# A change to a kernel

A Trainium2 kernel in raw Bass. Each change is traced through the code before it is run; then its result is given, and at the end why.

## The inputs

From the reference program:

~~~python
D_MODEL = 1024
BATCH = 1
SEQ = 1024
DEPTH = 1
N_META = 16
RWKV_HEADS = 8
HEAD_SIZE = 64
RWKV_WIDTH = RWKV_HEADS * HEAD_SIZE
CONV_GROUPS = 8
CONV_WIDTH = D_MODEL // 2
CONV_K = 3
DECAY_LORA = 64
AAA_LORA = 64
GATE_LORA = 128
N_EXPERTS = 32
TOP_K = 4
D_FF = D_MODEL
SWIGLU_ALPHA = 1.702
SWIGLU_LIMIT = 7.0
MOE_BLOCK = 128
NORM_EPS = 1e-5
LNX_EPS = 64e-5
IN_COLS = 3 * RWKV_WIDTH + 3 * CONV_WIDTH + 2 * D_MODEL
kernel_name = "hybrid_rwkv7_shortconv_moe_block"
_drawn_inputs = setup_inputs
def setup_inputs(seed: int = 0) -> dict:
    key = jax.random.key(seed)
    ks = iter(jax.random.split(key, 48))
    f32 = jnp.float32
    R, C, D = RWKV_WIDTH, CONV_WIDTH, D_MODEL
    def nrm(shape, scale):
        return scale * jax.random.normal(next(ks), shape, f32)
    def uni(shape):
        return jax.random.uniform(next(ks), shape, f32, 0.2, 0.8)
    n = jnp.arange(R, dtype=f32) / (R - 1)
    w0_base = (-6.5 + 5.0 * n ** 0.85)[None, :]
    return {
        "x": nrm((BATCH, SEQ, D), 1.0),
        "meta_tokens": nrm((N_META, D), 1.0),
        "ln1_g": 1.0 + nrm((DEPTH, D), 0.01),
        "w_in": nrm((DEPTH, D, IN_COLS), D ** -0.5),
        "mu_r": uni((DEPTH, R)),
        "mu_k": uni((DEPTH, R)),
        "mu_v": uni((DEPTH, R)),
        "mu_w": uni((DEPTH, D)),
        "mu_a": uni((DEPTH, D)),
        "mu_g": uni((DEPTH, D)),
        "w0": w0_base + nrm((DEPTH, R), 0.1),
        "w_w1": nrm((DEPTH, D, DECAY_LORA), D ** -0.5),
        "w_w2": nrm((DEPTH, DECAY_LORA, R), 0.1 * DECAY_LORA ** -0.5),
        "a0": nrm((DEPTH, R), 0.1),
        "w_a1": nrm((DEPTH, D, AAA_LORA), D ** -0.5),
        "w_a2": nrm((DEPTH, AAA_LORA, R), AAA_LORA ** -0.5),
        "w_g1": nrm((DEPTH, D, GATE_LORA), D ** -0.5),
        "w_g2": nrm((DEPTH, GATE_LORA, R), GATE_LORA ** -0.5),
        "k_k": 0.85 + nrm((DEPTH, R), 0.05),
        "k_a": 1.0 + nrm((DEPTH, R), 0.05),
        "r_k": nrm((DEPTH, R), 0.1),
        "lnx_g": 1.0 + nrm((DEPTH, R), 0.01),
        "lnx_b": nrm((DEPTH, R), 0.01),
        "w_o_rwkv": nrm((DEPTH, R, D), R ** -0.5),
        "conv_w": nrm((DEPTH, CONV_K, C), CONV_K ** -0.5),
        "w_o_conv": nrm((DEPTH, C, D), C ** -0.5),
        "w_o": nrm((DEPTH, D, D), D ** -0.5),
        "ln2_g": 1.0 + nrm((DEPTH, D), 0.01),
        "w_router": nrm((DEPTH, D, N_EXPERTS), D ** -0.5),
        "b_router": nrm((DEPTH, N_EXPERTS), 0.01),
        "w_e_gate": nrm((DEPTH, N_EXPERTS, D, D_FF), D ** -0.5),
        "b_e_gate": nrm((DEPTH, N_EXPERTS, D_FF), 0.01),
        "w_e_up": nrm((DEPTH, N_EXPERTS, D, D_FF), D ** -0.5),
        "b_e_up": nrm((DEPTH, N_EXPERTS, D_FF), 0.01),
        "w_e_down": nrm((DEPTH, N_EXPERTS, D_FF, D), D_FF ** -0.5),
        "b_e_down": nrm((DEPTH, N_EXPERTS, D), 0.01),
        "lnf_g": 1.0 + nrm((D,), 0.01),
    }
def setup_inputs(seed=0):
    import zlib
    import numpy as np
    out = dict(_drawn_inputs(seed))
    spreads = {}
    factors = {'mu_w': 8.0,
     'w_w1': 6.143,
     'w_w2': 4.264,
     'lnx_g': 13.944,
     'lnx_b': 13.353,
     'b_e_gate': 23.103,
     'b_e_up': 29.151,
     'b_e_down': 53.166,
     'lnf_g': 154.469,
     'ln2_g': 3.18,
     'b_router': 2.936}
    for name, (base, spread) in spreads.items():
        noise = np.random.default_rng([zlib.crc32(name.encode()), seed]).standard_normal(out[name].shape)
        drawn = base * np.exp(spread * noise) if base else spread * noise
        out[name] = jnp.asarray(drawn.astype(out[name].dtype))
    for name, factor in factors.items():
        out[name] = (out[name] * factor).astype(out[name].dtype)
    return out
~~~

## The kernel

This version passes the check below. Parts that the changes do not touch are left out, as marked.

~~~python
from contextlib import ExitStack
import concourse.bass as bass
from concourse import mybir
class Plan:
    def __init__(self, nc, at):
        self.nc, self.at = nc, at
    def __call__(self, name, shape, dt=mybir.dt.float32):
        size = 4
        for n in shape[1:]:
            size *= n
        t = self.nc.alloc_sbuf_tensor_at(name, shape, dt, offset=self.at)
        self.at += (size + 31) // 32 * 32
        return t[(slice(None),) * len(shape)]
def mixing_program(nc, ctx, a, bank, keep, shared):
    f32 = mybir.dt.float32
    f32r = mybir.dt.float32r
    u32 = mybir.dt.uint32
    ALU = mybir.AluOpType
    ACT = mybir.ActivationFunctionType
    AX = mybir.AxisListType
    D = 1024
    META = 16
    TOK = 1040
    NT = 10
    TP = TOK // NT
    KT = D // 128
    RW = 512
    NJ = RW // 128
    HS = 64
    NCH = 4
    CH = TOK // NCH
    NU = 2 * NT
    NB = NU // 4
    LEVELS = 7
    EPS = 1e-5
    LNX_EPS = 64e-5
    DECAY = 0.6065306597126334
    def sem(name):
        return ctx.enter_context(nc.semaphore(name))
# ... lines 40 to 43 left out
    START = shared['start']
    wk = Plan(nc, START)
    AT = wk("AT", [TP, NU, 4, TP])
# ... lines 47 to 53 left out
    X = wk("X", [TP, NU, 128])
# ... lines 55 to 57 left out
    S = wk("S", [128, NT + 1, HS])
    U = Plan(nc, START + 4 * NU * 4 * TP)("U", [TP, NU, HS])
# ... lines 60 to 107 left out
    mask4 = com("mask4", [TP, 4, TP])
    mlev = com("mlev", [TP, LEVELS, 128])
    m0t = mlev[:, 0, :]
    id2 = com("id2", [128, HS])
# ... lines 112 to 134 left out
    WO_EARLY = 6
# ... lines 136 to 145 left out
    def wo_raw(q):
        return wo_early[:, q, :] if q < WO_EARLY else wo_late[:, q - WO_EARLY, :]
    def wo_lo(q):
        return wo_early_lo[:, q, :] if q < WO_EARLY else wo_late_lo[:, q - WO_EARLY, :]
    shared.update(mT=mT, wo_hi=wo_hi, wo_raw=wo_raw, wo_lo=wo_lo, m_hi=m_hi, m_lo=m_lo, WO_EARLY=WO_EARLY,
                  after_hi=wk.at + 4 * KT * D, after_wo=wo.at, rt_end=early_at)
    VEC = {}
# ... lines 153 to 158 left out
    JV = {name: i for i, name in enumerate(('mu_r', 'mu_k', 'mu_v', 'w0', 'a0', 'k_k', 'k_a', 'r_k', 'lnx_g', 'lnx_b'))}
    def pj(name):
        return vj[:, JV[name]:JV[name] + 1]
    TA = 'bkav'
    Y_BANK = (0, 1, 7)
    PE_J = ([('z', c) for c in range(NCH)] + [('p', 'r', 0), ('p', 'r', 1)] + [('n', c) for c in range(NCH)]
            + [('p', 'r', 2), ('p', 'r', 3)] + [('p', 'v', c) for c in range(NCH)] + [('t', x, g) for x in TA for g in range(3)]
            + [('A', u) for u in range(NU)])
    STEPS = [(l, b) for l in range(1, LEVELS) for b in range(NB)]
    XA_AFTER = (1, 3, 4)
    for i in range(len(STEPS) + 2):
        if i < len(STEPS):
            PE_J.append(('P',) + STEPS[i])
        if 1 <= i <= len(STEPS):
            PE_J.append(('D',) + STEPS[i - 1])
        if i >= 2 and STEPS[i - 2][0] == LEVELS - 2:
            PE_J.append(('X',) + STEPS[i - 2])
        if i in XA_AFTER:
            PE_J.append(('xa', XA_AFTER.index(i)))
# ... lines 178 to 182 left out
    ACT_J = ([('p', 'k', c) for c in range(NCH)] + [(x, c) for c in range(NCH) for x in 'za'] + ['sq', 'E1', 'E2', 'E0', ('p', 'r', 0), ('p', 'r', 1)]
             + [('n', c) for c in range(NCH)] + [('p', 'r', 2), ('p', 'r', 3), ('p', 'v', 0), ('p', 'v', 1)]
             + [('p', 'v', 2), ('p', 'v', 3)] + [('t', x, g) for x in TA for g in range(3)]
             + [('xa', g) for g in range(3)] + [('T', LEVELS - 2, b) for b in range(NB)]
             + [('xc', g) for g in range(3)] + [('xb', g) for g in range(5)]
             + [('y', g) for g in range(3)] + [('ysq', c) for c in range(NCH)] + [('var', c) for c in range(NCH)])
    DVE_J = (['k_d', 'k', 'kkr'] + [('cs', c) for c in range(NT)]
             + ['csx', 'km', 'kmod', 'nmax', 'nrec', 'kk', 'at', 'ba', 'bh', 'kh', 'pc', 'r_d', 'r', 'rkb', 'rt', 'v_d', 'v']
             + [x for u in range(NU) for x in [('A', u)] + ([('T', 0, (u - 11) // 4)] if u in (11, 15) else [])])
    for i in range(len(STEPS) + 1):
        if i < len(STEPS):
            DVE_J.append(('P',) + STEPS[i])
        if i + 2 < NB:
            DVE_J.append(('T', 0, i + 2))
        if i >= 1:
            DVE_J.append(('R',) + STEPS[i - 1])
            if STEPS[i - 1][0] < LEVELS - 2:
                DVE_J.append(('T',) + STEPS[i - 1])
    DVE_J += ([('m', g) for g in range(2)] + [('nn', g) for g in range(2)] + ['S0'] + [('S', c) for c in range(NT)]
              + [('u', g, h) for g in range(2) for h in range(2)] + [('bo', c) for c in range(NCH)]
              + [('yc', c) for c in range(NCH)] + ['yrec', 'yn', 'yaff', 'ysum'] + [('yg', c) for c in range(NCH)])
    POOL_J = ['w2', 'wg2', 'vj', 'rows', 'cols'] + [(x, b) for b in range(NB) for x in ('M0', 'R0')]
    class Order:
        def __init__(self, sem, labels):
            self.sem, self.labels, self.next = sem, {x: i for i, x in enumerate(labels)}, 0
            assert len(self.labels) == len(labels)
        def done(self, eng, label, j, passed=None):
            eng.wait_ge(self.sem, j * len(self.labels) + self.labels[label] + 1)
            if passed is not None:
                eng.sem_inc(passed, 1)
        def mark(self, ins, label):
            assert self.labels[label] == self.next, label
            self.next = (self.next + 1) % len(self.labels)
            ins.then_inc(self.sem, 1)
    pe_j = Order(sem("pe_j"), PE_J)
    act_j = Order(sem("act_j"), ACT_J)
    dve_j = Order(sem("dve_j"), DVE_J)
# ... lines 220 to 260 left out
    def cols(w, c0, n=128):
        return w[:, bass.ds(c0, n)].rearrange("(k p) c -> p k c", p=128)
    def x_tile(t):
        if t == 0:
            return [((0, META), a['meta_tokens']), ((META, TP), a['x'][0:TP - META, :])]
        return [((0, TP), a['x'][TP * t - META:TP * (t + 1) - META, :])]
# ... lines 267 to 274 left out
        def load(i, c0):
            sp.dma_start(ring[:, i, :, :], cols(w_in, c0)).then_inc(ring_in[i], 16)
# ... lines 277 to 302 left out
        def load_gate(d, into, arrived, i):
            if i < 2:
                sp.dma_start(into[:, i, :, :], cols(w_in, d * 128 + 6 * RW + D * i)).then_inc(arrived[i], 16)
            else:
                sp.dma_start(into[:, 2, 0:4, :], cols(a['w_o_rwkv'], d * 128)).then_inc(arrived[2], 16)
                sp.dma_start(into[:, 2, 4:8, :], cols(a['w_o_conv'], d * 128)).then_inc(arrived[2], 16)
        def load_gates(d, into, arrived):
            for i in range(3):
                load_gate(d, into, arrived, i)
# ... lines 312 to 329 left out
    def on_gpsimd(pool):
        n = [0]
        def step(ins):
            n[0] += 1
            ins.then_inc(pool_c, 1)
            pool.wait_ge(pool_c, n[0])
        def select(out, op, base, pattern, cm, fill):
            step(nc.gpsimd.affine_select(out=out, in_=out, compare_op=op, fill=fill, base=base, pattern=pattern,
                                         channel_multiplier=cm))
# ... lines 339 to 353 left out
        select(m0t, ALU.is_gt, 0, [[0, 64], [1, 2]], 0, 0.0)
        for l in range(1, LEVELS - 1):
            b = 2 << l
            h = b // 2
# ... lines 358 to 375 left out
        def own_columns(c0):
            pool_j.mark(nc.gpsimd.tensor_copy(w2j[:, :], w2[:, c0]), 'w2')
            pool_j.mark(nc.gpsimd.tensor_copy(wg2j[:, :], wg2[:, c0]), 'wg2')
        own_columns(slice(0, 128))
        with pool.Fori(0, NJ) as j:
# ... lines 381 to 387 left out
            pool_j.done(pool, 'cols', j, pool_passed)
            for b in range(NB):
                dve_j.done(pool, ('A', 4 * b + 3), j, pool_passed)
                part = slice(4 * b, 4 * b + 4)
                pool_j.mark(nc.gpsimd.tensor_tensor(Tm[:, part, :], AT[:, part, 0, :], m0t[:, 0:TP].unsqueeze(1).to_broadcast([TP, 4, TP]),
                                                    ALU.mult), ('M0', b))
                pool_j.done(pool, ('M0', b), j, pool_passed)
# ... lines 395 to 398 left out
    def evac_groups():
        return ((0, 4), (4, 8), (8, 10))
    def on_scalar(act):
        for t in range(NT):
            act.wait_ge(x_got[t], 16 * len(x_tile(t)))
            if t:
                act.wait_ge(sq0_done, t)
# ... lines 406 to 420 left out
        with act.Fori(0, NJ) as j:
            def project_out(x, c, bk):
                act_j.mark(nc.scalar.activation(pb[:, 'rkv'.index(x), 2 + CH * c:2 + CH * (c + 1)], bank[bk][:, 0:CH], ACT.Copy),
                           ('p', x, c))
# ... lines 425 to 464 left out
            for g, (g0, g1) in enumerate(((0, 8), (8, 16), (16, 20))):
                pe_j.done(act, ('xa', g), j)
                act_j.mark(nc.scalar.activation(X[:, g0:g1, HS:128], bank[g % 2][0:TP, 0:HS * (g1 - g0)].rearrange(
                    "p (u n) -> p u n", n=HS), ACT.Copy), ('xa', g))
            for b in range(NB):
                pe_j.done(act, ('X', LEVELS - 2, b), j)
                act_j.mark(nc.scalar.activation(Tm[:, 4 * b:4 * b + 4, :], bank[6 + b % 2][0:TP, 0:4 * TP].rearrange(
                    "p (u n) -> p u n", n=TP), ACT.Copy), ('T', LEVELS - 2, b))
            for g, (g0, g1) in enumerate(evac_groups()):
                pe_j.done(act, ('xc', g), j)
# ... lines 475 to 491 left out
        def tokens_hi(c):
            nc.scalar.activation(xm_hi[:, :, CH * c:CH * (c + 1)], xnT[:, :, CH * c:CH * (c + 1)], ACT.Copy
                                 ).then_inc(xm_hi_done, 1)
        def weights_hi(i, arrived):
            act.wait_ge(ring_in[i], arrived)
            nc.scalar.activation(ring_hi[:, i, :, :], ring[:, i, :, :], ACT.Copy).then_inc(ring_hi_done, 1)
        def weights2_hi(i, arrived):
            act.wait_ge(ring2_in[i], arrived)
            nc.scalar.activation(ring2_hi[i][:, :, :], ring2[:, i, :, :], ACT.Copy).then_inc(ring2_hi_done, 1)
# ... lines 501 to 534 left out
    def on_vector(dve):
        def xnT_copy(t):
            dve.wait_ge(xnT_ps, t + 1)
            for h in range(2):
                nc.vector.tensor_tensor(xnT[:, 4 * h:4 * h + 4, TP * t:TP * (t + 1)],
                                        bank[2 * (t % 2) + h][:, 0:4 * TP].rearrange("p (k t) -> p k t", k=4),
                                        vec[:, VEC['ln1_g'] + 4 * h:VEC['ln1_g'] + 4 * h + 4].unsqueeze(2).to_broadcast(
                                            [128, 4, TP]), ALU.mult).then_inc(xnT_done, 1)
# ... lines 543 to 574 left out
        def tt(label, out, a_, b_, op):
            dve_j.mark(nc.vector.tensor_tensor(out, a_, b_, op), label)
        def stt(label, out, in0, s, in1, op0, op1):
            dve_j.mark(nc.vector.scalar_tensor_tensor(out=out, in0=in0, scalar=s, in1=in1, op0=op0, op1=op1), label)
        def chunks(x):
            return x.rearrange("p (c t) -> p c t", t=TP)
        with dve.Fori(0, NJ) as j:
            nc.vector.memset(pb[:, :, 0:2], 0.0).then_inc(pbz, 1)
            dve.wait_ge(pbz, j + 1)
            def shift_mix(x, dst):
                i = 'rkv'.index(x)
                act_j.done(dve, ('p', x, NCH - 1), j)
                tt(x + '_d', dst[:, :], pb[:, i, 1:TOK + 1], pb[:, i, 2:TOK + 2], ALU.subtract)
                dve_j.done(dve, x + '_d', j)
                stt(x, dst[:, :], dst[:, :], pj('mu_' + x), pb[:, i, 2:TOK + 2], ALU.mult, ALU.add)
# ... lines 590 to 622 left out
            def transpose_blocks(l, b):
                if l == 0:
                    pool_j.done(dve, ('R0', b), j)
                else:
                    dve_j.done(dve, ('R', l, b), j)
                dve_j.mark(nc.vector.transpose(Tw[:, 4 * b:4 * b + 4, :].rearrange("p u n -> p (u n)"),
                                               Rw[:, 4 * b:4 * b + 4, :].rearrange("p u n -> p (u n)")), ('T', l, b))
            for u in range(NU):
                pe_j.done(dve, ('A', u), j)
                if u == 0:
                    dve_j.done(dve, 'v', j)
                tt(('A', u), AT[:, u, :, :], bank[4 + u % 4][0:TP, 0:4 * TP].rearrange("p (m t) -> p m t", m=4), mask4[:, :, :],
                   ALU.mult)
                if u in (11, 15):
                    transpose_blocks(0, (u - 11) // 4)
            for i in range(len(STEPS) + 1):
                if i < len(STEPS):
                    l, b = STEPS[i]
                    pe_j.done(dve, ('P', l, b), j)
                    if i >= 2:
                        pe_j.done(dve, ('D',) + STEPS[i - 2], j)
                    src = bank[2 + i % 2]
                    if l == LEVELS - 1:
                        dve_j.mark(nc.vector.tensor_copy(P1[HS:TP, i % 2, :, 0:HS], src[HS:TP, 0:4 * HS].rearrange("p (m t) -> p m t", m=4)),
                                   ('P', l, b))
                    else:
                        tt(('P', l, b), P1[:, i % 2, :, :], src[0:TP, 0:4 * TP].rearrange("p (m t) -> p m t", m=4),
                           mlev[:, l, 0:TP].unsqueeze(1).to_broadcast([TP, 4, TP]), ALU.mult)
                if i + 2 < NB:
                    transpose_blocks(0, i + 2)
                if i >= 1:
                    l, b = STEPS[i - 1]
                    pe_j.done(dve, ('D', l, b), j)
                    src = bank[4 + (i - 1) % 2]
                    if l == LEVELS - 1:
                        dve_j.mark(nc.vector.tensor_copy(Rm[0:HS, 4 * b:4 * b + 4, HS:TP],
                                                         src[0:HS, 0:4 * (TP - HS)].rearrange("p (m t) -> p m t", m=4)), ('R', l, b))
                    else:
                        tt(('R', l, b), Rm[:, 4 * b:4 * b + 4, :], src[0:TP, 0:4 * TP].rearrange("p (m t) -> p m t", m=4),
                           Rm[:, 4 * b:4 * b + 4, :], ALU.add)
                    if l < LEVELS - 2:
                        transpose_blocks(l, b)
            for g in range(2):
# ... lines 666 to 674 left out
            dve_j.mark(nc.vector.tensor_copy(S[:, 1, :], np_[:, 0, :]), ('S', 0))
# ... lines 676 to 707 left out
        def tokens_lo(c):
            dve.wait_ge(xm_hi_done, c + 1)
            t = slice(CH * c, CH * (c + 1))
            nc.vector.tensor_tensor(xm_lo[:, :, t], xnT[:, :, t], xm_hi[:, :, t].bitcast(f32), ALU.subtract
                                    ).then_inc(xm_lo_done, 1)
        def weights_lo(i, n):
            dve.wait_ge(ring_hi_done, n)
            nc.vector.tensor_tensor(ring_lo[:, i, :, :], ring[:, i, :, :], ring_hi[:, i, :, :].bitcast(f32), ALU.subtract
                                    ).then_inc(ring_lo_done, 1)
        def weights2_lo(i, n):
            dve.wait_ge(ring2_hi_done, n)
            nc.vector.tensor_tensor(ring2_lo[:, i, :, :], ring2[:, i, :, :], ring2_hi[i][:, :, :].bitcast(f32), ALU.subtract
                                    ).then_inc(ring2_lo_done, 1)
# ... lines 721 to 737 left out
                    ins = nc.vector.tensor_scalar(c1[:, :], cpb[:, 1, 0:TOK], scal, None, ALU.mult)
                else:
                    ins = nc.vector.scalar_tensor_tensor(out=c1[:, :], in0=cpb[:, 1, w:w + TOK], scalar=scal, in1=c1[:, :],
                                                         op0=ALU.mult, op1=ALU.add)
                ins.then_inc(conv_step, 1)
                dve.wait_ge(conv_step, j * 6 + 8 + w)
            nc.vector.tensor_tensor(cv[:, bass.ds(j, 1), :].rearrange("p a t -> p (a t)"), cpb[:, 0, 2:], c1[:, :], ALU.mult
                                    ).then_inc(conv_step, 2)
            weights_lo(1, j * 3 + 5)
        nc.vector.memset(dz[:, 2:3], 0.0).then_inc(gate_mul, 6)
        def gate_steps(dd, last):
            for s in range(2):
                for c in range(NCH):
                    b = c % 2
                    dve.wait_ge(gate_sig, dd * 16 + 8 * s + 2 * c + 2)
                    for m in range(2):
                        nc.vector.tensor_tensor(gt[:, b, m, :], gt[:, b, m, :], bank[4 * b + 2 + m][:, 0:CH], ALU.mult
                                                ).then_inc(gate_mul, 1)
                    dve.wait_ge(gate_mul, dd * 24 + 12 * s + 3 * c + 8)
                    nc.vector.tensor_tensor(mT[:, bass.ds(2 * dd + s, 1), CH * c:CH * (c + 1)].rearrange("p a t -> p (a t)"),
                                            gt[:, b, 0, :], gt[:, b, 1, :], ALU.add).then_inc(gate_mul, 1)
                    if c in (1, 2):
                        if s == 0:
                            weights2_lo(c - 1, dd * 2 + c)
                        elif not last:
                            weights_lo(c - 1, dd * 2 + 3 * NJ + 2 + c)
        with dve.Fori(0, KT // 2 - 1) as dd:
            gate_steps(dd, False)
        gate_steps(KT // 2 - 1, True)
    def on_tensor(pe):
        pe.wait_ge(pool_c, 2)
        pe.wait_ge(vec_in, 16)
        nc.tensor.transpose(bank[7][:, 0:84], vrows[:, :], ident[0:84, 0:84]).then_inc(vec_ps, 1)
        for t in range(NT):
            pe.wait_ge(xn_done, t + 1)
            if t >= 2:
                pe.wait_ge(xnT_done, 2 * (t - 1))
            for k in range(KT):
                ins = nc.tensor.transpose(bank[2 * (t % 2) + k // 4][:, (k % 4) * TP:(k % 4 + 1) * TP],
                                          xn[:, t % 2, 128 * k:128 * (k + 1)], ident[0:TP, 0:TP])
            ins.then_inc(xnT_ps, 1)
        pe.wait_ge(xnT_done, 2 * NT)
        def mm(ps, lhsT, rhs, start=True, stop=True):
            return nc.tensor.matmul(ps, lhsT, rhs, start=start, stop=stop)
        def hp(h):
            return slice(HS * h, HS * (h + 1))
        def tp(c):
            return slice(TP * c, TP * (c + 1))
        def project_keys(c):
            for k in range(KT):
                ins = mm(bank[2 + c][:, 0:CH], ring[:, 1, k, :], xnT[:, k, CH * c:CH * (c + 1)], k == 0, k == KT - 1)
            ins.then_inc(k_ps, 1)
        pe.wait_ge(ring_in[1], 16)
        for c in range(NCH):
            project_keys(c)
        pe.wait_ge(lora_in, 48)
        for c in range(NCH):
            b = c % 2
            if c >= 2:
                pe.wait_ge(lora_done, 3 * (c - 1))
            pe.wait_ge(mix_done, 2 * c + 1)
            for k in range(KT):
                mm(bank[b][0:64, 0:CH], lraw[:, k, 0:64], xmix[:, b, 0, k, :], k == 0, k == KT - 1)
                ins = mm(bank[b][64:128, 0:CH], lraw[:, k, 64:128], xmix[:, b, 1, k, :], k == 0, k == KT - 1)
            ins.then_inc(lora_ps, 1)
            pe.wait_ge(mix_done, 2 * c + 2)
            for k in range(KT):
                ins = mm(bank[6 + b][:, 0:CH], lraw[:, k, 128:256], xmix[:, b, 2, k, :], k == 0, k == KT - 1)
            ins.then_inc(lora_ps, 1)
        pe.wait_ge(lora_done, 3 * NCH)
        with pe.Fori(0, NJ) as j:
            pool_j.done(pe, 'wg2', j)
            pe.wait_ge(col_free, j + 1)
            for c in range(NCH):
                if c >= 2:
                    act_j.done(pe, ('a', c - 2), j)
                mm(bank[c % 2][:, 0:CH], w2j[0:64, :], lw[0:64, CH * c:CH * (c + 1)])
                pe_j.mark(mm(bank[6 + c % 2][:, 0:CH], w2j[64:128, :], lw[64:128, CH * c:CH * (c + 1)]), ('z', c))
            for q in range(2 * NCH):
                x, c = 'rv'[q // NCH], q % NCH
                if c == 0:
                    pe.wait_ge(ring_in['rkv'.index(x)], j * 16 + 16)
                if q < 2:
                    act_j.done(pe, ('z', 2 + c), j)
                else:
                    act_j.done(pe, ('p', 'rv'[(q - 2) // NCH], (q - 2) % NCH), j)
                for k in range(KT):
                    ins = mm(bank[c % 2][:, 0:CH], ring[:, 'rkv'.index(x), k, :], xnT[:, k, CH * c:CH * (c + 1)], k == 0, k == KT - 1)
                pe_j.mark(ins, ('p', x, c))
                if q == 1:
                    act_j.done(pe, 'sq', j)
                    for b in range(NCH):
                        pe_j.mark(mm(bank[4 + b][:, 0:CH], bones[:, :], nrm[:, CH * b:CH * (b + 1)]), ('n', b))
            dve_j.done(pe, 'bh', j)
            q = 0
            for x in TA:
                if x in 'kv':
                    dve_j.done(pe, 'kh' if x == 'k' else 'v', j)
                for g, (g0, g1) in enumerate(evac_groups()):
                    if q >= 2:
                        act_j.done(pe, ('t', TA[(q - 2) // 3], (q - 2) % 3), j)
                    for c in range(g0, g1):
                        src = dict(v=v_t, b=bh, k=kh)[x][:, tp(c)] if x != 'a' else ar[:, c, 0, :]
                        ins = nc.tensor.transpose(bank[2 + q % 2][0:TP, 128 * (c - g0):128 * (c - g0 + 1)], src, ident[:, :])
                    pe_j.mark(ins, ('t', x, g))
                    q += 1
            for u in range(NU):
                c, h = u // 2, u % 2
                if u >= 4:
                    dve_j.done(pe, ('A', u - 4), j)
                b = bank[4 + u % 4]
                mm(b[0:TP, 0:2 * TP], bh[hp(h), tp(c)], ar[hp(h), c, :, :].rearrange("p m t -> p (m t)"))
                pe_j.mark(mm(b[0:TP, 2 * TP:4 * TP], kh[hp(h), tp(c)], ar[hp(h), c, :, :].rearrange("p m t -> p (m t)")),
                          ('A', u))
            act_j.done(pe, ('t', 'v', 2), j)
            act_j.done(pe, ('p', 'v', NCH - 1), j)
            def state_products(g):
                g0, g1 = ((0, 8), (8, 16), (16, 20))[g]
                dve_j.done(pe, ('A', g1 - 1), j)
                if g == 2:
                    act_j.done(pe, ('xa', 0), j)
                for u in range(g0, g1):
                    ins = mm(bank[g % 2][0:TP, HS * (u - g0):HS * (u - g0 + 1)], AT[:, u, 2, :], Vt[:, u // 2, hp(u % 2)])
                pe_j.mark(ins, ('xa', g))
            def transpose_r(l, b):
                if b >= 2:
                    act_j.done(pe, ('T', l, b - 2), j)
                for m in range(4):
                    ins = nc.tensor.transpose(bank[6 + b % 2][0:TP, TP * m:TP * (m + 1)], Rm[:, 4 * b + m, :], ident[0:TP, 0:TP])
                pe_j.mark(ins, ('X', l, b))
            for i in range(len(STEPS) + 2):
                if i < len(STEPS):
                    l, b = STEPS[i]
                    if l == LEVELS - 1:
                        act_j.done(pe, ('T', l - 1, b), j)
                    else:
                        dve_j.done(pe, ('T', l - 1, b), j)
                    if i >= 2:
                        dve_j.done(pe, ('P',) + STEPS[i - 2], j, pe_passed if l == LEVELS - 1 else None)
                    for m in range(4):
                        u = 4 * b + m
                        if l == LEVELS - 1:
                            ins = mm(bank[2 + i % 2][HS:TP, HS * m:HS * (m + 1)], AT[0:HS, u, 0, HS:TP], Tm[0:HS, u, 0:HS])
                        else:
                            ins = mm(bank[2 + i % 2][0:TP, TP * m:TP * (m + 1)], AT[:, u, 0, :], Tm[:, u, :])
                    pe_j.mark(ins, ('P', l, b))
                if 1 <= i <= len(STEPS):
                    l, b = STEPS[i - 1]
                    dve_j.done(pe, ('P', l, b), j, pe_passed if l == LEVELS - 1 else None)
                    for m in range(4):
                        u = 4 * b + m
                        if l == LEVELS - 1:
                            n = TP - HS
                            ins = mm(bank[4 + (i - 1) % 2][0:HS, n * m:n * (m + 1)], P1[HS:TP, (i - 1) % 2, m, 0:HS], Rm[HS:TP, u, HS:TP])
                        else:
                            ins = mm(bank[4 + (i - 1) % 2][0:TP, TP * m:TP * (m + 1)], P1[:, (i - 1) % 2, m, :], Rm[:, u, :])
                    pe_j.mark(ins, ('D', l, b))
                if i >= 2 and STEPS[i - 2][0] == LEVELS - 2:
                    l, b = STEPS[i - 2]
                    dve_j.done(pe, ('R', l, b), j)
                    transpose_r(l, b)
                if i in XA_AFTER:
                    state_products(XA_AFTER.index(i))
            dve_j.done(pe, ('R', LEVELS - 1, NB - 1), j)
            for g, (g0, g1) in enumerate(evac_groups()):
                if g == 2:
                    act_j.done(pe, ('xc', 0), j)
                for c in range(g0, g1):
                    for h in range(2):
                        ins = mm(bank[4 + g % 2][hp(h), TP * (c - g0):TP * (c - g0 + 1)], X[:, 2 * c + h, 0:HS],
                                 Rm[:, 2 * c + h, :])
                pe_j.mark(ins, ('xc', g))
            for g in range(5):
                if g >= 2:
                    act_j.done(pe, ('xb', g - 2), j)
                for m in range(4):
                    u = 4 * g + m
                    ins = mm(bank[6 + g % 2][0:TP, 128 * m:128 * (m + 1)], Rm[:, u, :], X[:, u, :])
                pe_j.mark(ins, ('xb', g))
            act_j.done(pe, ('xb', 4), j)
            for g in range(2):
                for c in range(5 * g, 5 * g + 5):
                    for h in range(2):
                        ins = mm(bank[2 + g][hp(h), HS * (c % 5):HS * (c % 5 + 1)], X[:, 2 * c + h, 0:HS], Bt[:, c, hp(h)])
                pe_j.mark(ins, ('m', g))
            for g in range(2):
                for c in range(5 * g, 5 * g + 5):
                    for h in range(2):
                        o = bank[4 + g][hp(h), HS * (c % 5):HS * (c % 5 + 1)]
                        mm(o, Bt[:, c, hp(h)], X[:, 2 * c + h, HS:128], True, False)
                        ins = mm(o, Kt[:, c, hp(h)], Vt[:, c, hp(h)], False, True)
                pe_j.mark(ins, ('nn', g))
            def y_at(c, h):
                g = min(c // 4, 2)
                return bank[Y_BANK[g]][hp(h), TP * (c - 4 * g):TP * (c - 4 * g + 1)]
            for c in range(NT):
                for h in range(2):
                    mm(y_at(c, h), Vt[:, c, hp(h)], AT[:, 2 * c + h, 3, :], c % 4 == 0, False)
            dve_j.done(pe, ('m', 1), j)
            for c in range(1, NT):
                dve_j.done(pe, ('S', c - 1), j, pe_passed)
                for h in range(2):
                    ins = mm(bank[6][hp(h), HS * (c % 2):HS * (c % 2 + 1)], mxt[hp(h), c, :], S[hp(h), c, :])
                pe_j.mark(ins, ('s', c))
                for h in range(2):
                    mm(bank[2][hp(h), 0:2 * TP], mxt[hp(h), c, :], ar[hp(h), c, :, :].rearrange("p m t -> p (m t)"))
            dve_j.done(pe, ('nn', 1), j)
            for g in range(2):
                for c in range(5 * g, 5 * g + 5):
                    for h in range(2):
                        ins = mm(bank[2 + 2 * g + h][0:TP, HS * (c % 5):HS * (c % 5 + 1)], x1t[hp(h), c, :], S[hp(h), c, :])
                pe_j.mark(ins, ('u', g))
            for c in range(NT):
                for h in range(2):
                    mm(y_at(c, h), S[hp(h), c, :], ar[hp(h), c, 1, :], False, False)
            dve_j.done(pe, ('u', 1, 1), j, pe_passed)
            for g, (g0, g1) in enumerate(evac_groups()):
                for c in range(g0, g1):
                    for h in range(2):
                        ins = mm(y_at(c, h), U[:, 2 * c + h, :], AT[:, 2 * c + h, 1, :], False, c + 1 == g1)
                pe_j.mark(ins, ('y', g))
            for c in range(NCH):
                pe_j.mark(mm(bank[2 + c][:, 0:CH], bones[:, :], rkb[:, CH * c:CH * (c + 1)]), ('bs', c))
            act_j.done(pe, ('y', 2), j)
            for c in range(NCH):
                pe_j.mark(mm(bank[(0, 1, 6, 7)[c]][:, 0:CH], wg2j[:, :], lg[:, CH * c:CH * (c + 1)]), ('g', c))
            for c in range(NCH):
                dve_j.done(pe, ('bo', c), j)
                pe_j.mark(mm(bank[2 + c][:, 0:CH], bones[:, :], y_t[:, CH * c:CH * (c + 1)]), ('mean', c))
            pe.wait_ge(ring_in[1], j * 16 + 32)
            dve_j.done(pe, ('yc', 0), j)
            project_keys(0)
            for c in range(NCH):
                act_j.done(pe, ('ysq', c), j)
                if c == 0:
                    dve_j.done(pe, ('yc', NCH - 1), j)
                if c >= 2:
                    act_j.done(pe, ('var', c - 2), j)
                pe_j.mark(mm(bank[4 + c % 2][:, 0:CH], bones[:, :], tmp[:, CH * c:CH * (c + 1)]), ('var', c))
            project_keys(1)
            for c in (2, 3):
                act_j.done(pe, ('var', c), j)
                project_keys(c)
        pe.wait_ge(col_free, NJ + 1)
        def three(ps, w_hi, w_lo, t, start, stop):
            mm(ps, w_hi, xm_hi[:, t[0], t[1]], start, False)
            mm(ps, w_hi, xm_lo[:, t[0], t[1]], False, False)
            return mm(ps, w_lo, xm_hi[:, t[0], t[1]], False, stop)
        with pe.Fori(0, NJ) as j:
            for i in range(3):
                pe.wait_ge(ring_lo_done, j * 3 + i + 1)
                for c in range(NCH):
                    if i == 0:
                        pe.wait_ge(xm_lo_done, c + 1)
                    if 4 * i + c >= 2:
                        pe.wait_ge(conv_ev, j * 12 + 4 * i + c - 1)
                    for k in range(KT):
                        ins = three(bank[c % 2][:, 0:CH], ring_hi[:, i, k, :], ring_lo[:, i, k, :],
                                    (k, slice(CH * c, CH * (c + 1))), k == 0, k == KT - 1)
                    ins.then_inc(conv_ps, 1)
            pe.wait_ge(conv_ev, j * 12 + 12)
        pe.wait_ge(conv_step, 6 * NJ + 6)
        def gate_steps(dd):
            for s in range(2):
                if s == 0:
                    pe.wait_ge(ring_in[2], dd * 32 + 32 + 32 * NJ)
                    pe.wait_ge(ring_lo_done, dd * 2 + 3 * NJ + 2)
                else:
                    pe.wait_ge(ring2_in[2], dd * 32 + 32)
                    pe.wait_ge(ring2_lo_done, dd * 2 + 2)
                for c in range(NCH):
                    b = 4 * (c % 2)
                    pe.wait_ge(gate_mul, dd * 24 + 12 * s + 3 * c + 3)
                    t = slice(CH * c, CH * (c + 1))
                    for i in range(2):
                        for k in range(KT):
                            if s == 0:
                                w_hi, w_lo = ring_hi[:, i, k, :], ring_lo[:, i, k, :]
                            else:
                                w_hi, w_lo = ring2_hi[i][:, k, :], ring2_lo[:, i, k, :]
                            three(bank[b + i][:, 0:CH], w_hi, w_lo, (k, t), k == 0, k == KT - 1)
                    for i, src in enumerate((yg, cv)):
                        for k in range(4):
                            ins = mm(bank[b + 2 + i][:, 0:CH], (ring, ring2)[s][:, 2, 4 * i + k, :], src[:, k, t],
                                     k == 0, k == 3)
                    ins.then_inc(gate_ps, 1)
        with pe.Fori(0, KT // 2 - 1) as dd:
            gate_steps(dd)
        gate_steps(KT // 2 - 1)
    return on_sync, on_gpsimd, on_scalar, on_vector, on_tensor
def experts_program(nc, ctx, a, bank, shared, out):
    f32 = mybir.dt.float32
    f32r = mybir.dt.float32r
    u32 = mybir.dt.uint32
    ALU = mybir.AluOpType
    ACT = mybir.ActivationFunctionType
    AX = mybir.AxisListType
    D = 1024
    META = 16
    TOK = 1040
    NT = 10
    TP = TOK // NT
    KT = D // 128
    E = 32
    TOPK = 4
    LIMIT = 7.0
    ALPHA = 1.702
    EPS = 1e-5
    ROWS = 128
    OV = 32
    WIDE = ROWS + OV
    MAXR = shared['rounds']
    SLOTS = shared['slots']
    MAXQ = 96
    assert MAXR < MAXQ
    HK, HC = 4, 512
    NPIECE = 12
    NRING = 4
    NRAW = 6
    LEAD = 3
# ... lines 1058 to 1061 left out
    def sem(name):
        return ctx.enter_context(nc.semaphore(name))
    gate_ps, up_ps, y_ps, ov_ps, tx_ps, ta_ps = bank[0], bank[1], bank[2:4], bank[4:6], bank[6], bank[7]
    mT, wo_hi, wo_raw, wo_lo, m_hi, m_lo = (shared[x] for x in ('mT', 'wo_hi', 'wo_raw', 'wo_lo', 'm_hi', 'm_lo'))
    WO_EARLY = shared['WO_EARLY']
# ... lines 1067 to 1072 left out
    FT = (TOK - META) // 128
# ... lines 1074 to 1077 left out
    LAST_COUNTS = (TOK - 1) // ROWS
# ... lines 1079 to 1102 left out
    before = rt("before", [TP, NT + 1, E])
# ... lines 1104 to 1137 left out
    def raw_piece(j):
        s = j % NRAW
        return raw_first[:, s, :, :] if s < 4 else raw_rest[:, s - 4, :, :]
# ... lines 1141 to 1174 left out
    WO_SPLITS = {}
    for x in [('m', 0)] + [('w', q) for q in range(KT)] + [('m', 1)] + [('w', q) for q in range(KT, 2 * KT)] + [('m', t) for t in range(2, NT)]:
        WO_SPLITS[x] = len(WO_SPLITS) + 1
    const_in = sem("const_in")
    bias_in = sem("bias_in")
# ... lines 1180 to 1208 left out
    def sems(name, n):
        return [sem(f"{name}{i}") for i in range(n)]
# ... lines 1211 to 1245 left out
    X_WIDE = (7, 8, 9, 10)
    def x_bank(f, wide):
        return ov_ps[0] if f == 1 and not wide else tx_ps
    def piece_of(j):
        if j < 8:
            return (w_gate, w_up)[j // 2 % 2], j % 2, j // 4
        return w_down, (j - 8) // 2, j % 2
# ... lines 1253 to 1272 left out
        def load(e_reg, n, j, wide):
            if wide:
                sp.wait_ge(ov_used, n + 1 - NRAW)
            else:
                sp.wait_ge(lo_done, n + 1 - NRAW + NRING)
            sp.sem_inc(sp_passed, 1)
            load_now(e_reg, j)
        def load_now(e_reg, j):
            w, kh, ch = piece_of(j)
            sp.dma_start(raw_piece(j).rearrange("p k c -> p (k c)"),
                         w[bass.ds(e_reg, 1), kh, ch, :, :].rearrange("a p c -> (a p) c")).then_inc(raw_in[j % NRAW], 16)
# ... lines 1284 to 1355 left out
        def make_pads():
            nc.gpsimd.iota(part_ov, pattern=[[4, 2]], base=0, channel_multiplier=0).then_inc(pads_done, 1)
            pool.wait_ge(pads_done, 3)
            for c in range(1, 4):
                nc.gpsimd.iota(part_ov[OV * c:OV * (c + 1), :], pattern=[[4, 2]], base=c, channel_multiplier=0).then_inc(pads_done, 1)
            pool.wait_ge(pads_done, 6)
            pool.dma_start(h_d[TOK:TOK + 64, :], xo_rows[OV:OV + 64, :]).then_inc(y_out[0], 16)
            for n in range(2):
                pool.dma_start(h_d[TOK + 64 + OV * n:TOK + 64 + OV * (n + 1), :], xo_rows[96:128, :]).then_inc(y_out[1], 16)
# ... lines 1365 to 1383 left out
        def get_biases(r):
            e = pool.value_load(table[0:1, bass.ds(r, 1)], min_val=0, max_val=E - 1)
            pool.dma_start(bias_t[0:6, :], bias_d[bass.ds(e, 1), :, :].rearrange("a n c -> (a n) c")).then_inc(bias_got, 16)
# ... lines 1387 to 1455 left out
        def gate_exp(u):
            act.wait_ge(gexp_in, u + 1)
            nc.scalar.activation(gates[:, u, :], gates[:, u, :], ACT.Exp).then_inc(gexp_done, 1)
        def split_m_hi(t):
            if t >= 2:
                act.wait_ge(wo_ps, 2 * (t - 1))
            nc.scalar.activation(m_hi[:, t % 2, :, :], mT[:, :, TP * t:TP * (t + 1)], ACT.Copy).then_inc(wo_m_hi_done, 1)
        def split_wo_hi(q):
            if q == 0:
                act.wait_ge(wo_in[0], 16)
            if q == WO_EARLY:
                act.wait_ge(wo_in[1], 16)
            if q == KT:
                act.wait_ge(wo_in[2], 16)
            nc.scalar.activation(wo_hi[:, q // KT, q % KT, :], wo_raw(q), ACT.Copy).then_inc(wo_m_hi_done, 1)
# ... lines 1471 to 1512 left out
        def split_hi(n, use, j):
            act.wait_ge(raw_in[j % NRAW], use)
            act.wait_ge(piece_used, n + 1)
            nc.scalar.activation(w_hi[:, j % NRING, :, :], raw_piece(j), ACT.Copy).then_inc(hi_done, 1)
        def x_hi_part(r, f, wide):
            act.wait_ge(xT_ps[f], r + 1)
            tx = x_bank(f, wide)[:, :].rearrange("p (k s) -> p k s", k=4)
            if f < 2:
                nc.scalar.activation(x_hi[:, 4 * f:4 * f + 4, :], tx, ACT.Copy).then_inc(xhi_done[f], 1)
            else:
                nc.scalar.activation(x_ov[:, 4 * (f - 2):4 * (f - 2) + 4, :], tx[:, :, 0:OV], ACT.Copy).then_inc(xov_done[f - 2], 1)
        def a_hi_part(r, h):
            act.wait_ge(aT_ps[0], r * 2 + h + 2)
            nc.scalar.activation(a_hi[:, 4 * h:4 * h + 4, :], ta_ps[:, :].rearrange("p (k s) -> p k s", k=4),
                                 ACT.Copy).then_inc(ahi_done, 1)
        def a_ov_part(r, h):
            act.wait_ge(aT_ps[1], r * 2 + h + 2)
            nc.scalar.activation(a_ov[:, 4 * h:4 * h + 4, :], ta_ps[:, 0:128].rearrange("p (c s) -> p c s", c=4),
                                 ACT.Copy).then_inc(aov_done, 1)
# ... lines 1532 to 1598 left out
        def link(ins):
            steps[0] += 1
            ins.then_inc(route, 1)
            dve.wait_ge(route, steps[0])
# ... lines 1603 to 1636 left out
        def split_m_lo(t):
            dve.wait_ge(wo_m_hi_done, WO_SPLITS['m', t])
            nc.vector.tensor_tensor(m_lo[:, t % 2, :, :], mT[:, :, TP * t:TP * (t + 1)], m_hi[:, t % 2, :, :].bitcast(f32),
                                    ALU.subtract).then_inc(wo_m_lo_done, 1)
        def split_wo_lo(q):
            dve.wait_ge(wo_m_hi_done, WO_SPLITS['w', q])
            nc.vector.tensor_tensor(wo_lo(q), wo_raw(q), wo_hi[:, q // KT, q % KT, :].bitcast(f32), ALU.subtract
                                    ).then_inc(wo_m_lo_done, 1)
# ... lines 1645 to 1720 left out
        def split_lo(n, j):
            dve.wait_ge(hi_done, n + 1)
            nc.vector.tensor_tensor(w_lo[:, j % NRING, :, :], raw_piece(j),
                                    w_hi[:, j % NRING, :, :].bitcast(f32), ALU.subtract).then_inc(lo_done, 1)
        def x_lo_part(r, f, wide):
            dve.wait_ge(xhi_done[f], r + 1)
            part = (slice(None), slice(4 * f, 4 * f + 4), slice(None))
            nc.vector.tensor_tensor(x_lo[part], x_bank(f, wide)[:, :].rearrange("p (k s) -> p k s", k=4), x_hi[part].bitcast(f32),
                                    ALU.subtract).then_inc(xlo_done[f], 1)
        def a_lo_part(r, h):
            dve.wait_ge(ahi_done, r * 2 + h + 1)
            part = (slice(None), slice(4 * h, 4 * h + 4), slice(None))
            nc.vector.tensor_tensor(a_lo[part], ta_ps[:, :].rearrange("p (k s) -> p k s", k=4), a_hi[part].bitcast(f32),
                                    ALU.subtract).then_inc(alo_done, 1)
# ... lines 1735 to 1782 left out
        def finish(t):
            dve.wait_ge(fstd_done, t + 1)
            nc.vector.reciprocal(frs[:, t:t + 1], frs[:, t:t + 1]).then_inc(frs_done, 1)
            dve.wait_ge(frs_done, t + 1)
            nc.vector.scalar_tensor_tensor(out=h_fin[:, t, :], in0=h_fin[:, t, :], scalar=frs[:, t:t + 1], in1=gf_b,
                                           op0=ALU.mult, op1=ALU.mult).then_inc(fin_done, 1)
# ... lines 1789 to 1805 left out
        def rank_tile(u):
            pe.wait_ge(chosen_done, u + 1)
            if u == 0:
                pe.wait_ge(pool_const, 2)
                pe.wait_ge(dve_const, 1)
            if u >= 2:
                pe.wait_ge(rank_read, u - 1)
            ps = bank[6 + u % 2][0:TP, E:2 * E]
            nc.tensor.matmul(ps, tri, chosen[:, u, :], start=True, stop=False)
            nc.tensor.matmul(ps, ones[:, 0:TP], before[:, u, :], start=False, stop=True).then_inc(rank_ps, 1)
# ... lines 1816 to 1853 left out
        def x_part(r, f, wide):
            pe.wait_ge(rows_in[f // 2], r * 16 + 16)
            if wide and f in (1, 2):
                pe.wait_ge(xlo_done[f - 1], r + 1)
            if f == 3:
                pe.wait_ge(xov_done[0], r + 1)
            for k in range(4):
                c = (4 * (f % 2) + k) * 128
                ins = nc.tensor.transpose(x_bank(f, wide)[:, k * 128:(k + 1) * 128], (x_rows, xo_rows)[f // 2][:, c:c + 128], ident[:, :])
            ins.then_inc(xT_ps[f], 1)
        def a_part(r, h, wide):
            pe.wait_ge(glu_done[0], r * 2 + h + 2)
            pe.wait_ge(alo_done, r * 2 + h + 1)
            if wide:
                pe.wait_ge(aov_done, r * 2 + h + 1)
            for k in range(4):
                ins = nc.tensor.transpose(ta_ps[:, k * 128:(k + 1) * 128], u_t[:, k * 128:(k + 1) * 128], ident[:, :])
            ins.then_inc(aT_ps[0], 1)
        def a_ov_part(r, h):
            pe.wait_ge(glu_done[1], r * 2 + h + 2)
            pe.wait_ge(alo_done, r * 2 + h + 2)
            nc.tensor.transpose(ta_ps[:, 0:128], u_ov, ident[:, :]).then_inc(aT_ps[1], 1)
        def products(ps, m_hi, m_lo, slot, k0, start, stop):
            for k in range(HK):
                hi, lo = m_hi[:, k0 + k, :], m_lo[:, k0 + k, :]
                nc.tensor.matmul(ps[:, :], hi, w_hi[:, slot, k, :], start=start and k == 0, stop=False)
                nc.tensor.matmul(ps[:, :], hi, w_lo[:, slot, k, :], start=False, stop=False)
                ins = nc.tensor.matmul(ps[:, :], lo, w_hi[:, slot, k, :], start=False, stop=stop and k == HK - 1)
            return ins
        def ov_products(ps, m, j, k0, start, stop):
            for k in range(HK):
                for c in range(4):
                    ins = nc.tensor.matmul(ps[OV * c:OV * (c + 1), 0:128], m[:, k0 + k, :], raw_piece(j)[:, k, 128 * c:128 * (c + 1)],
                                           start=start and k == 0, stop=stop and k == HK - 1)
            return ins
        def ov_bias(ps, kind, c0, start, stop):
            for c in range(4):
                ins = nc.tensor.matmul(ps[OV * c:OV * (c + 1), 0:128], kind_ov[:, kind, :],
                                       bias_t[:, c0 + 128 * c:c0 + 128 * (c + 1)].bitcast(f32), start=start, stop=stop)
            return ins
# ... lines 1894 to 1965 left out
def program(nc, a, out):
    f32 = mybir.dt.float32
    u32 = mybir.dt.uint32
    TOK, D, E, TOPK, ROWS = 1040, 1024, 32, 4, 128
    TP, NT = 104, 10
    MAXR = (TOK * TOPK + E * (ROWS - 1)) // ROWS + 2
    with ExitStack() as ctx:
        bank = [ctx.enter_context(nc.psum_tensor(f"bank{i}", [128, 512], f32)) for i in range(8)]
        hn_d = nc.dram_tensor("hn_d", (TOK + ROWS, D), f32).ap()
        h_d = nc.dram_tensor("h_d", (TOK + ROWS, D), f32).ap()
        slots = (TOK + ROWS - 1) // ROWS * ROWS
        slot_d = nc.dram_tensor("slot_d", ((E + 1) * slots, 2), u32).ap()
        bias_d = nc.dram_tensor("bias_d", (E, 6, D), f32).ap()
# ... lines 1979 to 1984 left out
        shared['zero_out'] = ctx.enter_context(nc.semaphore("zero_out"))
        for name in ("wo_add", "gate_mul"):
            shared[name] = ctx.enter_context(nc.semaphore(name))
        shared["h_in"] = [ctx.enter_context(nc.semaphore(f"h_in{n}")) for n in range(NT // 2)]
        shared["wo_in"] = [ctx.enter_context(nc.semaphore(f"wo_in{n}")) for n in range(3)]
        empty_rows = [hn_d[TOK:TOK + ROWS, :]]
        shared.update(hn_d=hn_d, h_d=h_d, slot_d=slot_d, slots=slots, bias_d=bias_d, rounds=MAXR, empty_rows=empty_rows,
                      zeroed=16 * len(empty_rows))
        mixing = mixing_program(nc, ctx, a, bank, keep, shared)
        assert keep.at <= shared['start']
# ... lines 1995 to 1997 left out
        def _(sp):
            for part in (mixing, experts):
                part[0](sp)
        @block.gpsimd
        def _(pool):
            for part in (mixing, experts):
                part[1](pool)
        @block.scalar
        def _(act):
            for part in (mixing, experts):
                part[2](act)
        @block.vector
        def _(dve):
            for part in (mixing, experts):
                part[3](dve)
        @block.tensor
        def _(pe):
            for part in (mixing, experts):
                part[4](pe)
_INS = ['x', 'meta_tokens', 'ln1_g', 'w_in', 'mu_r', 'mu_k', 'mu_v', 'mu_w', 'mu_a', 'mu_g', 'w0', 'w_w1', 'w_w2', 'a0', 'w_a1', 'w_a2',
        'w_g1', 'w_g2', 'k_k', 'k_a', 'r_k', 'lnx_g', 'lnx_b', 'w_o_rwkv', 'conv_w', 'w_o_conv', 'w_o', 'ln2_g', 'w_router', 'b_router',
        'w_e_gate', 'b_e_gate', 'w_e_up', 'b_e_up', 'w_e_down', 'b_e_down', 'lnf_g']
_VECTORS = ['mu_w', 'mu_a', 'mu_g', 'ln1_g', 'mu_r', 'mu_k', 'mu_v', 'w0', 'a0', 'k_k', 'k_a', 'r_k', 'lnx_g', 'lnx_b', 'conv_w']
def kernel(**inputs):
# ... lines 2022 to 2029 left out
    for name, x in laid_out.items():
# ... lines 2031 to 2034 left out
        ap = nc.dram_tensor(f"in_{name}", x.shape, _mybir.dt.from_np(x.dtype), kind="ExternalInput").ap()
        a[name] = ap if name in ('meta_tokens', 'lnf_g') else ap[0]
    out = nc.dram_tensor("out_0", (1024, 1024), _mybir.dt.float32, kind="ExternalOutput").ap()
# ... lines 2038 to 2041 left out
~~~

## The check

Each version is built for the chip and then run in the instruction-level simulator with its race detector on. The run must end, and the outputs must be finite and agree with the reference within bounds. A version can fail by a data race, a semaphore race, a deadlock, NaN or inf, wrong values, a read of memory that it has not written, or a refusal by the build. The simulator fills memory that was never written with NaN and refuses most reads of bytes that still belong to an earlier tile. The race detector takes semaphore waits and drains, with what follows from them, as order. Queue order serves between TensorE's matmuls and transposes, except in the row-tile case below; on another engine it does not order a compute instruction's write after an earlier compute instruction's read, whatever the distance. It also counts as data races, when nothing orders them, two engines on one PSUM bank and 32-partition quadrant, reads included; two matmuls from different row tiles of one tiling mode into one bank and quadrant; and two Pool instructions in which different Q7 cores both read or both write the same 16 partitions, the cores being counted from each operand's start partition. A wait on an engine's compute instruction covers its earlier compute instructions. Most reads of SBUF or PSUM bytes last written under another tensor's name are refused, padding included.

## Change 1, to the kernel above

~~~diff
--- before.py
+++ after.py
@@ -865,6 +865,9 @@
                 for m in range(4):
                     ins = nc.tensor.transpose(bank[6 + b % 2][0:TP, TP * m:TP * (m + 1)], Rm[:, 4 * b + m, :], ident[0:TP, 0:TP])
                 pe_j.mark(ins, ('X', l, b))
+            def keep_busy(i, n):
+                for _ in range(n):
+                    mm(bank[4 + i % 2][0:TP, 4 * TP - 8:4 * TP + 88], AT[:, 0, 0, :], AT[:, 0, 3, 0:96])
             for i in range(len(STEPS) + 2):
                 if i < len(STEPS):
                     l, b = STEPS[i]
@@ -892,12 +895,15 @@
                         else:
                             ins = mm(bank[4 + (i - 1) % 2][0:TP, TP * m:TP * (m + 1)], P1[:, (i - 1) % 2, m, :], Rm[:, u, :])
                     pe_j.mark(ins, ('D', l, b))
+                    if l == LEVELS - 1:
+                        keep_busy(i - 1, 2 if b == NB - 1 else 1)
                 if i >= 2 and STEPS[i - 2][0] == LEVELS - 2:
                     l, b = STEPS[i - 2]
                     dve_j.done(pe, ('R', l, b), j)
                     transpose_r(l, b)
                 if i in XA_AFTER:
                     state_products(XA_AFTER.index(i))
+            keep_busy(len(STEPS) - 1, 1)
             dve_j.done(pe, ('R', LEVELS - 1, NB - 1), j)
             for g, (g0, g1) in enumerate(evac_groups()):
                 if g == 2:
~~~

### Trace

1. The diff, hunk by hunk.
 - Hunk 1 defines `keep_busy(i, n)`: n fp32 matmuls into `bank[4 + i % 2][0:TP, 4 * TP - 8:4 * TP + 88]`, stationary `AT[:, 0, 0, :]`, moving `AT[:, 0, 3, 0:96]`, no wait and no increment.
 - Hunk 2 calls `keep_busy(i - 1, 2 if b == NB - 1 else 1)` right after the mark of `('D', l, b)` when `l == LEVELS - 1`.
 - The same hunk calls `keep_busy(len(STEPS) - 1, 1)` after the step loop, before the wait on `('R', LEVELS - 1, NB - 1)`.

2. Shapes and legality. TP = 104, so the columns are 408:504, 96 wide, inside the 512 fp32 of one bank. K = 104, M = 104, N = 96; the output is `[104, 96]` at partition 0, in PSUM, with both operands in SBUF. All of this is legal for TensorE.

3. Are the operands written? `AT[:, 0, :, :]` comes from the vector mark `('A', 0)`. `state_products(0)` has already waited on `dve_j.done(pe, ('A', g1 - 1), j)` with g1 = 8, which covers the earlier instruction. The first call is at i = 26, far after i = 1. GpSimd only reads AT. This closes on those lines.

4. Labels and counts. `PE_J` gains no label and the new matmuls have no `then_inc`, so `Order.mark` still meets its labels in order. No semaphore value moves and no deadlock can come from this.

5. Do the new matmuls spoil data in the bank? NB = 5 and len(STEPS) = 30; l = 6 occupies steps 25 to 29. At that level D writes `bank[4 + (i - 1) % 2][0:HS, n * m:n * (m + 1)]` with n = 40, columns 0:160. Columns 408:504 are disjoint. `start=True` clears written bits of the whole bank in the touched quadrants, but each D matmul is a finished single-shot product, so nothing accumulates later onto those bits. The values survive.

6. Are earlier readers of the bank finished? First trip, i = 26: `keep_busy(25, 1)` writes bank 5. The former reader of bank 5 is R of step 23, issued in vector iteration 24. D of step 25 waits on the vector mark P of step 25, made in iteration 25, after R23. That wait covers R23, so this side is ordered.

7. Is the reader of the D just produced ordered against the new matmul? Tensor order in i = 26: P26 into bank 2, mark; D25 into bank 5, mark; then `keep_busy(25, 1)` into bank 5. Vector order in its i = 26: wait P26, wait D24, copy to P1; then `pe_j.done(dve, ('D', l, b), j)` for D25, and `tensor_copy(Rm[0:HS, ...], src[0:HS, ...])` reading bank 5 partitions 0:64. That wait is met by D25's own increment, and the new matmul comes after it in the queue. Nothing makes the copy wait for the new matmul, and the tensor queue waits for no R25 before issuing it. The matmul writes partitions 0:104, quadrants 0 to 3; the copy reads quadrants 0 and 1 of the same bank. Disjoint columns do not help: the Trainium skill's PSUM page counts a collision by bank and 32-partition quadrant, whichever addresses are touched.

8. Middle trip, i = 28: D27 and then `keep_busy(27, 1)` into bank 5, while R27 is free to read bank 5. The shape is identical. Last trip, i = 30: D29 into bank 5, then two new matmuls into bank 5, with R29 released by D29.

9. The call after the loop: `keep_busy(29, 1)` writes bank 5 again, before `dve_j.done(pe, ('R', LEVELS - 1, NB - 1), j)`. That wait would have ordered R29, but it stands after the matmul, so R29 and the write stay unordered.

10. Do row tiles add a second conflict? D uses rows 64:104 with 64 output columns; the new matmul uses rows 0:104 and the full array, so they are not row tiles of one mode. Later `('xc', 1)` in bank 5 follows on the same tensor queue and after the R29 wait. Neither adds anything.

11. Weighing. Values, bounds, counts and operands hold. The fault is the missing order between each new matmul and the vector read of the same bank and quadrants, present from i = 26 of the first j and independent of timing for a detector that follows waits. The forecast is a data race on PSUM bank 5, first at step 25.

Verdict before the run: it fails with a data race (chance of passing: 4 in 100).

### Result

The version failed with a data race.

~~~text
PsumBankConflict: PSUM bank conflict (core 0): DVE READ(bank5) and the earlier PE WRITE(bank5) both use PSUM bank 5, partitions 0-31, and nothing orders them: the earlier instruction is PE instruction #614 and engine DVE is only synchronized with PE instructions through #613.
Prior Instruction I-5639 :  PE Matmult out=[dt.float32@bank5_set+408:[[512, 104], [1, 96]]] in=[dt.float32@AT_55_set+312:[[8320, 104], [1, 96]], dt.float32@AT_55_set:[[8320, 104], [1, 104]]] start_tensor_calc=True stop_tensor_calc=True tile_size=(128, 128) tile_position=(0, 0) 
Current Instruction I-3319 : DVE TensorCopy wait:S[pe_j]>=R[DVE_tmp_3316] out=[dt.float32@Rw_57_set+64:[[2560, 64], [128, 4], [1, 40]]] in=[dt.float32@bank5_set:[[512, 64], [1, 160]]]  update:S[dve_j]++1
~~~

## Trying a fix

Step 7 found this: PE #614 is `keep_busy(25, 1)` at bank5+408; #613 is the last D25 matmul, and DVE TensorCopy I-3319 is R25. The matmuls need banks without an open reader; `bank[i % 2]` serves every call, steps 8 and 9 included.

~~~diff
--- before.py
+++ after.py
@@ -868,5 +868,5 @@
             def keep_busy(i, n):
                 for _ in range(n):
-                    mm(bank[4 + i % 2][0:TP, 4 * TP - 8:4 * TP + 88], AT[:, 0, 0, :], AT[:, 0, 3, 0:96])
+                    mm(bank[i % 2][0:TP, 4 * TP - 8:4 * TP + 88], AT[:, 0, 0, :], AT[:, 0, 3, 0:96])
             for i in range(len(STEPS) + 2):
                 if i < len(STEPS):
~~~

Banks 0 and 1 were last read by the scalar `xa` copies. P25 waits for `('T', 5, 0)`, which follows them in `ACT_J`. The next use is the y products, whose `c % 4 == 0` matmuls start both partition halves afresh, and the scalar y reads wait for a later tensor mark. Counts and space do not change. The remaining risk is a left-out line that uses bank 0 or 1 in this stretch; that looks unlikely. Chance of passing: 93 in 100.

The patched version passed the check.

The run confirms that the matmuls in banks 0 and 1 race with nothing the detector follows, and that values hold; the patched version was not run on a chip. The patch cures the fault, adds no wait and gives up no matmul. The try's forecast guessed at left-out lines: for other uses of banks 0 and 1, and for the scalar reads of y. No other printed place needs mending.

## Why change 1 failed

The rule that decides is in the check's statement and on the PSUM page of the Trainium skill: two engines collide by bank and 32-partition quadrant. Before the change, the next tensor write to the bank of R was D two steps later, which waits for a vector mark made after R, or `xc`, which waits for R of step 29. A chip would be at risk too when the accesses overlap in time; that overlap was not run here.

The trace in hindsight. Step 7 decided it, and the message confirms it for step 25. The pairs of steps 8 and 9, at steps 27 and 29 and after the loop, were not reached by the failing run. Nor were those at steps 26 and 28, which the trace leaves unnamed and which have the same shape in bank 4. The patched version moves all of them to banks 0 and 1. Its pass also bears out, in the simulator, steps 3 and 4: the operands are written, and matmuls without an increment disturb no label count.

To carry over. When a matmul is added behind one whose increment releases another engine's PSUM read, check whether it writes the same bank and 32-partition quadrants, since disjoint columns do not separate them. If it does, order the matmul and that read with a wait, or move the matmul to a bank whose last reader an existing wait already covers and which holds no data or open accumulation still needed.
